# A change to a kernel

A Trainium2 kernel in Tile. Each change is traced through the code before it is run; then its result is given, and at the end why.

## The inputs

From the reference program:

~~~python
D_MODEL = 1024
BATCH = 1
SEQ = 128
DEPTH = 4
DEC_BATCH = 1
DEC_SEQ = 512
PAST_LEN = 128
GRID_W = 64
N_MIXERS = 4
N_FNET = (DEPTH + 3) // 4
N_ATTN = (DEPTH + 2) // 4
N_POOL = (DEPTH + 1) // 4
N_GMLP = DEPTH // 4
N_GROUPS = 4
GROUP_W = D_MODEL // N_GROUPS
HEAD_DIM = 128
N_Q_HEADS = D_MODEL // HEAD_DIM
N_KV_HEADS = 2
Q_PER_KV = N_Q_HEADS // N_KV_HEADS
Q_W = N_Q_HEADS * HEAD_DIM
KV_W = N_KV_HEADS * HEAD_DIM
QKV_W = Q_W + 2 * KV_W
Q_BLOCK = 128
ROPE_THETA = 10000.0
POOL_HALF = (1, 2, 4, 8)
CHUNK = 128
GMLP_W = 2 * D_MODEL
GMLP_GROUPS = 4
GMLP_GW = GMLP_W // GMLP_GROUPS
D_FF = ((8 * D_MODEL // 3 + 127) // 128) * 128
ALPHA = (2 * DEPTH) ** 0.25
BETA = (8 * DEPTH) ** -0.25
LN_EPS = 1e-6
kernel_name = "hybrid_diffusion_prefix_trunk_step"
F32 = jnp.float32
~~~

The reference program's inputs, by name, type and shape:

~~~text
x_prompt: float32 [1, 128, 1024]
x_sample: float32 [1, 512, 1024]
cache_k: float32 [1, 1, 128, 2, 128]
cache_v: float32 [1, 1, 128, 2, 128]
c: float32 [1, 1024]
c_ctx: float32 [1024]
w_mod: float32 [4, 1024, 6144]
b_mod: float32 [4, 6144]
ln_g: float32 [4, 2, 1024]
ln_b: float32 [4, 2, 1024]
ffn_w_up: float32 [4, 1024, 5632]
ffn_conv_w: float32 [4, 3, 2816]
ffn_conv_b: float32 [4, 2816]
ffn_w_down: float32 [4, 2816, 1024]
fnet_w_o: float32 [1, 1024, 1024]
attn_w_qkv: float32 [1, 1024, 1536]
attn_q_norm: float32 [1, 128]
attn_k_norm: float32 [1, 128]
attn_w_o: float32 [1, 1024, 1024]
pool_w: float32 [1, 4, 256, 256]
pool_scale: float32 [1, 1024]
gmlp_w_in: float32 [1, 1024, 4096]
gmlp_b_in: float32 [1, 4096]
gmlp_ln_g: float32 [1, 2048]
gmlp_ln_b: float32 [1, 2048]
gmlp_w_s: float32 [1, 4, 128, 128]
gmlp_b_s: float32 [1, 4, 128]
gmlp_w_o: float32 [1, 2048, 1024]
~~~

## The kernel

This version passes the check below. Parts that the changes do not touch are left out, as marked.

~~~python
import math
import types
from contextlib import ExitStack
import numpy as np
import concourse.bass as bass
import concourse.tile as tile
from concourse import mybir
F32 = mybir.dt.float32
F32R = mybir.dt.float32r
AF = mybir.ActivationFunctionType
ALU = mybir.AluOpType
AX = mybir.AxisListType
D = 1024
NK = 8
TS = 512
TP = 128
T = TS + TP
DEPTH = 4
DFF = 2816
NJ = DFF // 128
ALPHA = (2 * DEPTH) ** 0.25
EPS = 1e-6
EPS_POST = EPS / (ALPHA * ALPHA)
NQ = 8
NKV = 2
POOL_HALF = (1, 2, 4, 8)
NGRP = 4
GMW = 2 * D
HALVES = ((0, 256), (256, 640), (0, 384), (384, 640))
HW = 384
SEGS = (((0, 256, 0),), ((256, 512, 0), (512, 640, 1)), ((0, 384, 0),), ((384, 512, 0), (512, 640, 1)))
FFN_CHUNKS = {None: ((0, 7), (7, 14), (14, 22)), 3: ((0, 6), (6, 11), (11, 15), (15, 22))}
SKEW = {None: 7, 2: 6, 3: 6, 1: 6, 0: 6}
KEEP = {None: 4, (0, 0): 3, (1, 1): 5, (3, 1): 5, (1, 0): 3, (3, 0): 5}
MOD32 = (2, 0)
SPLIT = {None: 6, 3: 11, 2: 4, 1: 7}
SPLIT_POOL = {None: False, 0: 1}
SPLIT_AHEAD = {None: 2, 0: 0}
SPLIT_H = {None: 12, 2: 11, 1: 14, 3: 5, 0: 14}
KEPT = 2
SEVEN = {None: NJ, 3: 7}
HT = T // 2
BG = {None: 1, 0: 0.95}
A_SPLIT = 4
A_AHEAD = 1
LAG = 3
VPRE = ((0, 1), (0, 1), (0,), ())
V_AHEAD = 5
BAND_RANGE = ((0, 136), (120, 264), (248, 392), (376, 512), (512, 640))
BAND_KIND = (0, 1, 1, 2, 3)
LNT = 7
AHEAD = {None: (1, 2), (3, 0, 1): (3, 0), (3, 0, 0): (1, 1), (0, 1, 1): (0, 3), (0, 0, 0): (2, 3), (2, 1, 0): (2, 0), (3, 1, 3): (1, 3), (2, 0, 0): (1, 1), (2, 0, 1): (1, 3), (1, 0, 1): (2, 2), (2, 1, 1): (1, 0)}
AHEAD_L = 4
LN_A = {None: (8, 16, 16, 16, 16, 24, 24, 24, 32, 32, 40, 48, 48, 48, 48, 48, 56, 56, 56, 56), (0, 1): (4, 15, 20, 20, 26, 30, 30, 30, 33, 39, 45, 49, 49, 52, 53, 54, 61, 61, 62, 62), (2, 1): (6, 11, 16, 17, 21, 26, 26, 27, 33, 34, 48, 52, 57, 63, 63, 63, 63, 72, 76, 81), (0, 0): (0, 15, 15, 19, 22, 24, 26, 32, 37, 37, 48, 48, 58, 58, 59, 59, 60, 61, 70, 80), (1, 0): (5, 15, 17, 17, 17, 19, 21, 29, 29, 29, 44, 47, 51, 53, 53, 53, 58, 62, 73, 78), (1, 1): (10, 15, 15, 20, 20, 26, 30, 30, 33, 33, 47, 48, 60, 61, 61, 61, 61, 61, 61, 64), (3, 0): (9, 14, 17, 17, 20, 22, 22, 23, 26, 30, 43, 49, 49, 53, 53, 57, 57, 57, 60, 60), (3, 1): (8, 23, 23, 24, 24, 26, 30, 30, 30, 40, 41, 45, 55, 58, 60, 61, 67, 68, 68, 68)}
LN_B = {None: ((8, 1), (16, 9), (56, 1), (64, 9)), (0, 0): ((0, 1), (12, 9), (51, 1), (65, 9)), (2, 0): ((7, 1), (8, 9), (42, 1), (63, 9)), (1, 0): ((12, 1), (16, 9), (52, 1), (53, 9)), (0, 1): ((2, 1), (15, 9), (58, 1), (63, 9)), (2, 1): ((10, 9), (15, 1), (48, 1), (60, 9)), (3, 0): ((8, 1), (23, 9), (58, 9), (65, 1))}
LN_P = ((4, 1), (16, 1), (22, 4), (23, 3), (24, 1), (38, 2), (44, 2), (45, 1), (51, 1), (52, 3), (54, 1))
V_LNG = 0
V_LNB = V_LNG + DEPTH * 2 * NK
V_BMOD = V_LNB + DEPTH * 2 * NK
V_CW = V_BMOD + DEPTH * 48
V_CB = V_CW + DEPTH * 3 * NJ
V_PS = V_CB + DEPTH * NJ
V_BU = V_PS + NK
V_QG = V_BU + 16
V_KG = V_QG + 1
V_C = V_KG + 1
V_CC = V_C + NK
V_GG = V_CC + NK
V_GB = V_GG + 16
V_N = V_GB + 16
def at(d, key):
    return d.get(key, d[None])
def steps(g, n):
    for _ in range(n):
        next(g, None)
def finish(g):
    while True:
        try:
            next(g)
        except StopIteration as e:
            return e.value
class Kern:
    def __init__(self, ctx, tc, a):
        self.tc, self.nc, self.a = tc, tc.nc, a
        self.n = 0
        P = lambda name, bufs, **kw: ctx.enter_context(tc.tile_pool(name=name, bufs=bufs, **kw))
        self.cp = P("cp", 1)
        self.actp = P("actp", 18)
        self.hlp = P("hlp", 7)
        self.rawp = P("rawp", 4)
        self.tmpp = P("tmpp", 5)
        self.smp = P("smp", 2)
        PS = bass.MemoryType.PSUM
        self.mmp = P("mmp", 4, space=PS)
        self.bcp = P("bcp", 3, space=PS)
        self.stp = P("stp", 1, space=PS)
    def nm(self, s):
        self.n += 1
        return f"{s}{self.n}"
    def act(self, shape=(128, 2, T), dt=F32R):
        return self.actp.tile(list(shape), dt, tag="act", name=self.nm("act"))
    def tmp(self, shape, dt=F32):
        return self.tmpp.tile(list(shape), dt, tag="tmp", name=self.nm("tmp"))
    def raw(self, shape):
        return self.rawp.tile(list(shape), F32, tag="raw", name=self.nm("raw"))
    def small(self, tag, shape, bufs=2):
        return self.smp.tile(list(shape), F32, tag=tag, name=self.nm(tag), bufs=bufs)
    def mm(self, shape=(128, 512)):
        return self.mmp.tile(list(shape), F32, tag="mm", name=self.nm("mm"))
    def bc(self, shape=(128, 512)):
        return self.bcp.tile(list(shape), F32, tag="bc", name=self.nm("bc"))
    def st(self, shape):
        return self.stp.tile(list(shape), F32, tag="st", name=self.nm("st"))
    def load(self, dst, src):
        self.nc.sync.dma_start(dst, src)
    def unit(self, src, shape, e=None, dma=False):
        nc = self.nc
        r = self.raw(shape)
        self.load(r, src)
        hl = self.hlp.tile([128, 2] + list(shape[1:]), F32R, tag="hl", name=self.nm("hl"))
        self.halves(hl, r, e, dma)
        return hl
    def halves(self, hl, r, e=None, dma=False):
        nc = self.nc
        nc.scalar.copy(hl[:, 0], r)
        if dma:
            nc.scalar.activation(hl[:, 1], r, AF.Copy, scale=-1.0)
            nc.gpsimd.dma_start(hl[:, 1].bitcast(F32), r, accum_op=ALU.add)
        else:
            (e or nc.vector).tensor_sub(hl[:, 1], r, hl[:, 0])
    def split(self, dst, src, e=None):
        self.nc.scalar.copy(dst[:, 0], src)
        (e or self.nc.vector).tensor_sub(dst[:, 1], src, dst[:, 0])
    def mm3(self, out, lhs, rhs, start, stop, on=False):
        t = self.nc.tensor
        t.matmul(out, lhs[0], rhs[0], start=start, stop=False, skip_group_check=on)
        t.matmul(out, lhs[0], rhs[1], start=False, stop=False, skip_group_check=on)
        t.matmul(out, lhs[1], rhs[0], start=False, stop=stop, skip_group_check=on)
    def vec(self, col, n=1):
        return self.vecs[:, col:col + n]
    def table(self, f, x):
        self.nc.scalar.activation(self.small("tab", [128, 1]), x.bitcast(F32), f)
    def consts(self):
        nc, a = self.nc, self.a
        cp = self.cp
        self.vecs = cp.tile([128, V_N], F32, name="vecs")
# ... lines 147 to 149 left out
        self.identr = cp.tile([128, 128], F32R, name="identr")
        nc.scalar.copy(self.identr, idt)
        self.ident = self.identr[:, :].bitcast(F32)
        self.onesD = cp.tile([128, 1], F32, name="onesD")
        nc.vector.memset(self.onesD, 1.0 / D)
        self.ones = cp.tile([128, 128], F32, name="ones")
        nc.vector.memset(self.ones, 1.0)
        self.onesH = cp.tile([128, 1], F32, name="onesH")
        nc.vector.memset(self.onesH, 1.0 / 128)
        self.mhalf = cp.tile([128, 8], F32, name="mhalf")
        nc.vector.memset(self.mhalf, -0.5)
        self.x = cp.tile([128, NK, T], F32, name="x")
        self.cond = cp.tile([128, NK, 2], F32, name="cond")
        nc.scalar.activation(self.cond[:, :, 0], self.vec(V_C, NK), AF.Silu)
        nc.scalar.activation(self.cond[:, :, 1], self.vec(V_CC, NK), AF.Silu)
        self.condr = cp.tile([128, NK, 4], F32R, name="condr")
        nc.scalar.copy(self.condr[:, :, 0:2], self.cond)
        nc.vector.tensor_sub(self.condr[:, :, 2:4], self.cond, self.condr[:, :, 0:2])
        self.cbc = self.hlp.tile([128, 2, D], F32, tag="hl", name="cbc")
        nc.vector.memset(self.cbc[:, 0, 0:2], 0.0)
        self.aps = [cp.tile([128, T + 3], F32, name=f"ap{i}") for i in range(2)]
        self.bgq, self.bgf = [], 0.0
        self.mod = [cp.tile([128, 6, NK, 2], F32, name=f"mod{i}") for i in range(DEPTH)]
    def cond_rows(self):
        nc = self.nc
        for g in range(2):
            for i in range(2):
                ps = self.mm()
                for k in range(4):
                    nc.tensor.transpose(ps[:, 128 * k:128 * k + 128], self.cond[:, 4 * i + k, g:g + 1].to_broadcast([128, 128]),
                                        self.ident)
                nc.scalar.copy(self.cbc[:, g, 512 * i:512 * i + 512], ps)
    def mod_post(self, L, ft, n, ps, lo=None):
        nc = self.nc
        ch, kt = divmod(ft, NK)
        dst = self.mod[L][:, ch, kt:kt + n, :]
        nc.vector.tensor_tensor(out=dst, in0=ps, in1=self.vec(V_BMOD + 48 * L + ft, n).unsqueeze(2)
                                .to_broadcast([128, n, 2]), op=ALU.add)
        if lo is not None:
            nc.vector.tensor_add(dst, dst, lo)
        if ch in (1, 4):
            nc.vector.tensor_scalar(out=dst, in0=dst, scalar1=1.0, scalar2=None, op0=ALU.add)
        elif ch in (2, 5):
            nc.vector.tensor_scalar(out=dst, in0=dst, scalar1=1.0 / ALPHA, scalar2=None, op0=ALU.mult)
    def mod_mv(self, fb):
# ... lines 195 to 219 left out
        yield
    def mod_dve(self, L, f0, f1):
        nc = self.nc
        acc = self.small("macc", [128, 16, 2, 2], bufs=1)[:, 0:f1 - f0]
        for f in range(f0, f1):
            r = self.raw([128, D])
            self.load(r, self.a["wmod"][L - 1, f] if L else self.a["wmodg"][f - 40])
            for i in range(2):
                sl = slice(512 * i, 512 * i + 512)
                for g in range(2):
                    nc.vector.scalar_tensor_tensor(out=self.bc(), in0=r[:, sl], scalar=1.0, in1=self.cbc[:, g, sl],
                                                   op0=ALU.mult, op1=ALU.mult, accum_out=acc[:, f - f0, g, i:i + 1])
                yield
        nc.vector.tensor_add(acc[:, :, :, 0], acc[:, :, :, 0], acc[:, :, :, 1])
        for f in range(f0, f1, NK):
            self.mod_post(L, f, NK, acc[:, f - f0:f - f0 + NK, :, 0])
    def bg(self, n):
        self.bgf += n
        n = int(self.bgf)
        self.bgf -= n
        while n > 0 and self.bgq:
            try:
                next(self.bgq[0])
                n -= 1
            except StopIteration:
                self.bgq.pop(0)
    def bg_all(self):
        while self.bgq:
            self.bg(100)
    def m(self, L, ch, kt, g):
        return self.mod[L][:, ch, kt, g:g + 1]
    def sums_new(self, half):
        w = HALVES[half][1] - HALVES[half][0]
        S = types.SimpleNamespace(first=None, last=None, pool=True, nt=w // 128, n=0)
        if w <= 256:
            t = self.tmp([128, 2, w])
            S.s = (t[:, 0], t[:, 1])
        else:
            S.s = (self.tmp([128, w]), self.tmp([128, w]))
        return S
    def sums_add(self, S, z, t=None, scale=None, bias=None, pool=True):
        nc = self.nc
        src, kw = (z, {}) if t is None else (t, dict(scale=scale, bias=bias))
# ... lines 263 to 272 left out
    def sums_end(self, S):
        if S.last is not None:
            (self.nc.gpsimd if S.pool else self.nc.vector).tensor_add(S.s[1], S.s[1], S.last)
            S.last = None
# ... lines 277 to 307 left out
    def centre(self, MU, half, ahead):
        a, b = HALVES[half]
        ts = []
        for k in range(NK + ahead):
            if k < NK:
                t = self.small("lnt", [128, b - a], LNT)
                self.nc.vector.tensor_sub(t, self.x[:, k, a:b], MU)
                ts.append(t)
            if k >= ahead:
                yield k - ahead, ts[k - ahead]
    def ln1(self, t, R, L, which, half, k, S=None):
        nc = self.nc
        a, b = HALVES[half]
        z = self.x[:, k, a:b]
        scale = self.vec(V_LNG + 16 * L + 8 * which + k)
        bias = self.vec(V_LNB + 16 * L + 8 * which + k)
        nc.vector.tensor_mul(t, t, R)
        nc.scalar.activation(z, t, AF.Identity, scale=scale, bias=bias)
        if S is not None:
            self.sums_add(S, z, t, scale, bias, pool=False)
# ... lines 328 to 345 left out
    def late_steps(self, box):
        a, b = HALVES[0]
        for k in range(NK):
            self.split(box["h"][k][:, :, a:b], box["h32"][:, k, :])
            yield
    def late(self, box):
        steps(self.late_steps(box), 99)
    def evac(self, ps, L, ch, m, half, gate=None):
        nc = self.nc
        a, _ = HALVES[half]
        for s0, s1, g in SEGS[half]:
            sc = self.m(L, ch, m, g) if gate is None else gate[:, m, g:g + 1]
            nc.vector.scalar_tensor_tensor(out=self.x[:, m, s0:s1], in0=ps[:, s0 - a:s1 - a], scalar=sc,
                                           in1=self.x[:, m, s0:s1], op0=ALU.mult, op1=ALU.add)
    def project(self, gs, units, L, ch, after, fill=None, halves=(0, 1)):
# ... lines 361 to 364 left out
        for half in halves:
            S = self.sums_new(half)
# ... lines 367 to 386 left out
    def new_h(self):
        return [self.act() for _ in range(NK)]
    def up_mm(self, hs, w, half):
        a, b = HALVES[half]
        ps = self.mm([128, b - a])
        for k in range(NK):
            self.mm3(ps, (w[:, 0, k], w[:, 1, k]), (hs[k][:, 0, a:b], hs[k][:, 1, a:b]), k == 0, k == NK - 1)
        return ps
    def up_mm32(self, h32, w):
        a, b = HALVES[0]
        ps = self.mm([128, b - a])
        for k in range(NK):
            self.nc.tensor.matmul(ps, w[:, k, :], h32[:, k, :], start=k == 0, stop=k == NK - 1)
            if k < NK - 1:
                yield 1
        return ps
    def raw_unit(self, src, shape=(128, NK, 128)):
        r = self.raw(shape)
        self.load(r, src)
        return r
    def ffn_a(self, ap, ps, half):
        nc = self.nc
        if half == 0:
            nc.scalar.copy(ap[:, 1:257], ps)
        else:
            nc.scalar.copy(ap[:, 257:513], ps[:, 0:256])
            nc.scalar.copy(ap[:, 514:642], ps[:, 256:384])
    def ffn_g(self, L, j, ap, bA, bB, neg=False):
        nc = self.nc
        cw = lambda i: self.vec(V_CW + (3 * L + i) * NJ + j)
        if neg:
            c = self.tmp([128, T + 1])
            nc.scalar.activation(c, ap[:, 0:T + 1], AF.Identity, scale=cw(0), bias=self.vec(V_CB + L * NJ + j))
            for i in (1, 2):
                nc.vector.scalar_tensor_tensor(out=c, in0=ap[:, i:i + T + 1], scalar=cw(i), in1=c, op0=ALU.mult, op1=ALU.add)
            nc.scalar.activation(c, c, AF.Gelu_apprx_tanh)
            g = self.tmp([128, T])
            for x, y, ps in ((0, 0, bA), (HT, HT, bB[:, 0:512 - HT]), (512, 513, bB[:, 512 - HT:HT])):
                w = ps.shape[1]
                nc.vector.scalar_tensor_tensor(out=g[:, x:x + w], in0=ps, scalar=-1.0, in1=c[:, y:y + w],
                                               op0=ALU.mult, op1=ALU.mult)
            o = self.act()
            self.split(o, g)
            return o
        c = self.tmp([128, T])
        segs = ((slice(0, 512), 0), (slice(512, 640), 513))
        for sl, o in segs:
            n = sl.stop - sl.start
            nc.scalar.activation(c[:, sl], ap[:, o:o + n], AF.Identity, scale=cw(0), bias=self.vec(V_CB + L * NJ + j))
            for i in (1, 2):
                nc.vector.scalar_tensor_tensor(out=c[:, sl], in0=ap[:, o + i:o + i + n], scalar=cw(i), in1=c[:, sl],
                                               op0=ALU.mult, op1=ALU.add)
        nc.scalar.activation(c, c, AF.Gelu_apprx_tanh)
        g = self.tmp([128, T])
        nc.vector.tensor_mul(g[:, 0:256], c[:, 0:256], bA)
        nc.vector.tensor_mul(g[:, 256:640], c[:, 256:640], bB)
        o = self.act()
        self.split(o, g)
        return o
    def pads(self):
        for ap in self.aps:
            for c in (0, 513, 642):
                self.nc.gpsimd.memset(ap[:, c:c + 1], 0.0)
    def ffn_pre(self, L, box):
# ... lines 451 to 454 left out
        hold, late = at(SPLIT, L), self.late_steps(box)
        split, v = {}, n - hold
        for u in range(n):
            if u % 2 == 0:
                t = self.act([128, 2, 256], F32)
                box["held"].append(t)
            if u >= n - at(SPLIT_H, L):
                steps(late, 2)
            while v < min(n, u + at(SPLIT_AHEAD, L) + 1):
                if v == n - hold:
                    steps(late, 99)
                split[v] = self.unit(a["wup"][L, v], [128, NK, 128], nc.gpsimd if v % 2 and at(SPLIT_POOL, L) else None)
                v += 1
            if u < n - hold:
                ps = yield from self.up_mm32(box["h32"], self.raw_unit(a["wup"][L, u]))
            else:
                w = split.pop(u)
                ps = self.up_mm(box["h"], w, 0)
                if u >= n - KEPT:
                    box["kept"][u] = w
                yield 5
            nc.scalar.copy(t[:, u % 2], ps)
            yield 1
    def ffn(self, L, box, side, after):
# ... lines 479 to 481 left out
        def wu(i):
            return self.unit(a["wup"][L, i], [128, NK, 128])
        def skew():
            for j in range(at(SKEW, L) - 1, -1, -1):
                t = held[j]
                wa, wb = [box["kept"].pop(u) if u in box["kept"] else wu(u) for u in (2 * j, 2 * j + 1)]
                ap = self.aps[j % 2]
                self.ffn_a(ap, t[:, 0], 0)
                self.ffn_a(ap, self.up_mm(hs, wa, 1), 1)
                self.bg(at(BG, L))
                bB = self.up_mm(hs, wb, 1)
                self.bg(at(BG, L))
                gs[j] = self.ffn_g(L, j, ap, t[:, 1], bB)
        def up(j):
            wa, wb = wu(2 * j), wu(2 * j + 1)
            ap = self.aps[j % 2]
            self.ffn_a(ap, self.up_mm(hs, wa, 0), 0)
            self.bg(at(BG, L))
            self.ffn_a(ap, self.up_mm(hs, wa, 1), 1)
            self.bg(at(BG, L))
            bA = self.up_mm(hs, wb, 0)
            self.bg(at(BG, L))
            bB = self.up_mm(hs, wb, 1)
            self.bg(at(BG, L))
            gs[j] = self.ffn_g(L, j, ap, bA, bB)
        def down_unit(k0, k1):
            def f(m):
                w = self.unit(a["wdn"][L, m, :, k0:k1, :], [128, k1 - k0, 128])
                return lambda i: (w[:, 0, i], w[:, 1, i])
            return f
        def down(k0, k1, last, beside=iter(())):
            us = down_unit(k0, k1)
            g = [gs[j] for j in range(k0, k1)]
            if last:
                self.project(g, us, L, 5, after, halves=(2, 3) if L in (1, 3) else (0, 1))
                return
            for m in range(NK):
                w = us(m)
                for half in range(2):
                    x0, x1 = HALVES[half]
                    ps = self.mm([128, x1 - x0])
                    for i in range(k1 - k0):
                        self.mm3(ps, w(i), (g[i][:, 0, x0:x1], g[i][:, 1, x0:x1]), i == 0, i == k1 - k0 - 1)
                    self.evac(ps, L, 5, m, half)
                    self.bg(at(BG, L))
                steps(beside, 1)
        def seven_pre():
            acts = [self.act([128, 2, 2, HT]) for _ in range(3)]
            n1, n2, t3 = [], [], []
            v = nc.vector
            fl = lambda x: x.bitcast(F32)
            A, B = slice(0, HT), slice(HT, T)
            for k in range(4):
                if k < 2:
                    room = [acts[k][:, 0], acts[k][:, 1], acts[2][:, k]]
                else:
                    t = self.hlp.tile([128, 3, 2, HT], F32R, tag="hl", name=self.nm("op"))
                    room = [t[:, i] for i in range(3)]
                up, lo = fl(hs[k][:, :, :]), fl(hs[k + 4][:, :, :])
                w, z = self.tmp([128, 2, HT]), self.tmp([128, 2, HT])
                v.tensor_sub(w, up[:, :, A], up[:, :, B])
                v.tensor_add(w[:, 0], w[:, 0], w[:, 1])
                self.split(room[0], w[:, 0])
                v.tensor_sub(z, lo[:, :, B], up[:, :, B])
                v.tensor_add(z[:, 0], z[:, 0], z[:, 1])
                self.split(room[1], z[:, 0])
                yield
                v.scalar_tensor_tensor(out=z[:, 0], in0=z[:, 0], scalar=-1.0, in1=up[:, 0, A], op0=ALU.mult, op1=ALU.subtract)
                v.tensor_sub(z[:, 0], z[:, 0], up[:, 1, A])
                self.split(room[2], z[:, 0])
                v.scalar_tensor_tensor(out=z[:, 0], in0=z[:, 0], scalar=-1.0, in1=lo[:, 0, A], op0=ALU.mult, op1=ALU.subtract)
                v.tensor_sub(z[:, 0], z[:, 0], lo[:, 1, A])
                self.split(hs[k][:, :, B], z[:, 0])
                for o, r in zip((n1, t3, n2), room):
                    o.append(r)
                yield
            b = lambda k, sl: (hs[k][:, 0, sl], hs[k][:, 1, sl])
            pair = lambda t: (t[:, 0], t[:, 1])
            yield ([b(k, slice(0, HT)) for k in range(4)], [b(k + 4, slice(0, HT)) for k in range(4)],
                   [pair(t) for t in n2], [pair(t) for t in n1], [pair(t) for t in t3],
                   [b(k + 4, slice(HT, T)) for k in range(4)], [b(k, slice(HT, T)) for k in range(4)])
        def up7(j, ops):
            v = nc.vector
            ra, rb = self.raw_unit(a["wup"][L, 2 * j]), self.raw_unit(a["wup"][L, 2 * j + 1])
            new = lambda n=8: self.hlp.tile([128, 2, n, 128], F32R, tag="hl", name=self.nm("hl"))
            a1, a2, b1, b2 = ra[:, 0:4], ra[:, 4:8], rb[:, 0:4], rb[:, 4:8]
            S = self.hlp.tile([128, 16, 128], F32, tag="hl", name=self.nm("sums"))
            v.tensor_add(S[:, 4:8], b1, b2)
            v.tensor_add(S[:, 0:4], a1, b1)
            v.tensor_add(S[:, 8:12], a1, S[:, 4:8])
            v.tensor_add(S[:, 12:16], a2, S[:, 8:12])
            wA, wB, wC, wD = new(), new(), new(), new(4)
            self.halves(wA, ra, dma=True)
            self.halves(wB, S[:, 8:16])
            self.halves(wC, S[:, 0:8])
            self.halves(wD, b2)
            X, Y, Z = self.mm([128, HT]), self.mm([128, HT]), self.bc([128, HT])
            def prod(ps, w, k0, rhs, first):
                for k in range(4):
                    self.mm3(ps, (w[:, 0, k0 + k], w[:, 1, k0 + k]), rhs[k], first and k == 0, k == 3, not first)
            def keep(ps):
                t = self.small("lnt", [128, HT], LNT)
                nc.scalar.copy(t, ps)
                return t
            ap = self.aps[j % 2]
            prod(X, wA, 0, ops[0], True)
            r1 = keep(X)
            prod(Y, wA, 4, ops[1], True)
            v.tensor_add(ap[:, 1:1 + HT], r1, Y)
            self.bg(at(BG, L))
            prod(X, wB, 0, ops[2], False)
            r2 = keep(X)
            prod(Z, wC, 4, ops[3], True)
            m5 = keep(Z)
            self.bg(at(BG, L))
            prod(X, wC, 0, ops[4], False)
            v.tensor_add(m5, m5, X)
            prod(Z, wB, 4, ops[5], False)
            v.tensor_add(ap[:, 1 + HT:513], r2[:, 0:512 - HT], Z[:, 0:512 - HT])
            v.tensor_add(ap[:, 514:642], r2[:, 512 - HT:HT], Z[:, 512 - HT:HT])
            self.bg(at(BG, L))
            prod(X, wD, 0, ops[6], False)
            self.bg(at(BG, L))
            gs[j] = self.ffn_g(L, j, ap, X, m5, neg=True)
        if L == 0:
            self.bgq.append(self.mod_dve(0, 40, 48))
        ops = None
        pend = None
        for ci, (k0, k1) in enumerate(at(FFN_CHUNKS, L)):
            if ci == 0:
                skew()
            for j in range(max(k0, at(SKEW, L)), k1):
                if j >= at(SEVEN, L):
                    up7(j, ops)
                else:
                    up(j)
                side(j)
                if pend is not None and j == k0:
                    pre7 = seven_pre() if j + 1 == at(SEVEN, L) else iter(())
                    down(*pend, False, pre7)
                    ops = next(pre7, ops)
                    pend = None
            pend = (k0, k1)
        self.bg_all()
        down(*pend, True)
    def boundary(self, L, which, box, pre=None):
        def ln(half, S):
# ... lines 629 to 632 left out
            MU, R = next(st)
            yield
            if L == DEPTH - 1 and which == 1:
                a, b = HALVES[half]
                for k, t in self.centre(MU, half, AHEAD_L):
# ... lines 638 to 642 left out
            if half in (0, 2):
                if which == 1 and nL == 2:
                    box["hf"] = [self.act([128, 2, T], F32) for _ in range(NK // 2)]
                else:
                    box["h"] = self.new_h()
                    box["h32"] = self.hlp.tile([128, NK, 256], F32, tag="hl", name=self.nm("h32"))
            S = self.sums_new(half)
# ... lines 650 to 655 left out
            MU, R = next(st)
# ... lines 657 to 660 left out
        def after(half, S):
            g = ln(half, S)
            if half in (0, 2):
                return g
            sched = list(LN_P if half == 3 else at(LN_B, (L, which)))
            n = 0
            for i, w in enumerate(pre(box) if pre is not None else ()):
                n += w
                while sched and sched[0][0] <= n:
                    steps(g, sched.pop(0)[1])
            steps(g, 99)
        return after
    def fnet(self, after):
        nc, a = self.nc, self.a
        def mods(*fbs):
            for fb in fbs:
                yield from self.mod_mv(fb)
# ... lines 678 to 699 left out
        F = [self.unit(a["dft_t"][:, 2 * i:2 * i + 2, :], [128, 2, 512]) for i in range(2)]
# ... lines 701 to 725 left out
        def feat(g):
            Ag = A.pop(g)
            for lt in range(2):
                ls = slice(128 * lt, 128 * lt + 128)
                out = self.tmp([128, T])
                P, Q = self.mm(), self.mm()
# ... lines 732 to 754 left out
        CS = self.unit(a["dft_c"], [128, 2, 2, 256])
# ... lines 756 to 770 left out
        def us(m):
            w = self.unit(a["wfo"][m], [128, NK, 128])
            return lambda i: (w[:, 0, i], w[:, 1, i])
        self.project(o, us, 0, 2, after, lambda: steps(m69, 2))
    def attention_pre(self, box):
        nc, a = self.nc, self.a
        kq = [self.act([128, 2, T], F32) for _ in range((NKV + NQ) // 2)]
        msq = self.smp.tile([128, NKV + NQ, 5], F32, tag="msq", name="msq", bufs=1)
        inv = self.smp.tile([128, NKV + NQ, 5], F32, tag="rq", name="rq", bufs=1)
# ... lines 780 to 782 left out
        def flush():
            while pend:
                i, x0, x1, sq = pend.pop(0)
                n = (x1 - x0) // 128
                st = self.mm([128, 3])
                for t in range(n):
                    nc.tensor.matmul(st[:, t:t + 1], sq[:, 128 * t:128 * t + 128], self.onesH, start=True, stop=True)
                nc.vector.tensor_scalar(out=msq[:, i, x0 // 128:x1 // 128], in0=st[:, 0:n], scalar1=EPS, scalar2=None,
                                        op0=ALU.add)
        def head(i, half, ps):
            x0, x1 = HALVES[half]
            flush()
            sq = self.tmp([128, HW])[:, 0:x1 - x0]
            nc.scalar.activation(sq, ps, AF.Square)
            nc.scalar.activation(dst(i)[:, x0:x1], ps, AF.Identity, scale=self.vec(V_KG if i < NKV else V_QG))
            pend.append((i, x0, x1, sq))
        V = self.hlp.tile([128, 2, 4, 256], F32R, tag="hl", name="V")
        kp, vp = self.aps[0][:, 0:256].rearrange("p (a b) -> p a b", a=2), self.aps[0][:, 256:512]
        def vals(t, ps):
            if t < 4:
                self.split(V[:, :, t, :], ps)
            else:
                nc.scalar.copy(vp, ps)
                self.load(a["new_v"], vp)
# ... lines 807 to 834 left out
    def attention(self, box, after):
# ... lines 836 to 840 left out
        ninv = self.smp.tile([128, NQ, 5], F32, tag="ninv", name="ninv", bufs=1)
# ... lines 842 to 847 left out
        Vc = self.rawp.tile([128, 2, 256], F32R, tag="raw", name="Vc")
        self.split(Vc, cr[:, 1])
        K = []
        def rope(x):
            t = self.tmp([128, TS])
            for p in (0, 32, 64, 96):
                q = p ^ 32
                self.load(t[p:p + 32, :], x[q:q + 32, 0:TS])
            nc.vector.tensor_mul(t, t, sin)
            nc.gpsimd.tensor_mul(x[:, 0:TS], x[:, 0:TS], cos)
            nc.vector.tensor_add(x[:, 0:TS], x[:, 0:TS], t)
        def finish(i):
            nc.gpsimd.tensor_tensor(out=inv[:, i, :], in0=msq[:, i, :], in1=self.mhalf[:, 0:5], op=ALU.pow)
            x = dst(i)
            if i < NKV:
                R = [self.mm(), self.mm([128, 128])]
# ... lines 864 to 885 left out
        def vtile(t):
            ps = self.mm([128, 256])
            for k in range(NK):
                sl = slice(128 * t, 128 * t + 128)
                self.mm3(ps, (hs[k][:, 0, sl], hs[k][:, 1, sl]), (wv[k // 4][:, 0, k % 4], wv[k // 4][:, 1, k % 4]),
                         k == 0, k == NK - 1)
            flush()
            vals(t, ps)
# ... lines 894 to 929 left out
        def inv_sums(h, i):
            k = 256 * ((2 * h + i) % 2)
            return self.aps[1][:, k:k + 256]
# ... lines 933 to 970 left out
        def q_split(h):
            oh = self.act()
            self.split(oh[:, :, 0:TS], dst(NKV + h)[:, 0:TS])
            o.append(oh)
# ... lines 975 to 991 left out
        def us(m):
            w = self.unit(a["wao"][m], [128, NK, 128])
            return lambda i: (w[:, 0, i], w[:, 1, i])
        self.table(AF.Gelu_apprx_tanh, o[NQ - 1][:, 1, T - 1:T])
        self.project(o, us, 1, 2, after)
    def pool_pre(self, box):
# ... lines 998 to 1000 left out
        gate = self.smp.tile([128, NK, 2], F32, tag="pgate", name="pgate", bufs=1)
# ... lines 1002 to 1009 left out
        def hw(ts):
            for i in range(2):
                for t in ts:
                    ps = self.mm()
                    for gi in range(2):
                        for kt in range(2):
                            nc.tensor.matmul(ps[:, 256 * gi:256 * gi + 256], box["hf"][2 * i + gi][:, kt, 128 * t:128 * t + 128],
                                             w[i][:, gi, kt, :], start=(gi == 0 and kt == 0), stop=(gi == 1 and kt == 1))
                    nc.scalar.copy(u[t][:, 512 * i:512 * i + 512], ps)
                    yield 4
        def mix(half):
            x0, x1 = HALVES[half]
            S = self.sums_new(half)
            for m in range(NK):
                ps = self.mm([128, x1 - x0])
                nc.tensor.matmul(ps, zero[:, 0:128], zero[:, 0:x1 - x0], start=True, stop=False)
                for t in range(5):
                    lo, hi = BAND_RANGE[t]
# ... lines 1028 to 1040 left out
        S = yield from mix(0)
        for _ in self.after[2, 0](0, S):
            yield 2
    def pool(self, box, after):
        hw, mix = box["pool"]
        finish(hw((3, 4)))
        after(1, finish(mix(1)))
    def gmlp_pre(self, box):
# ... lines 1049 to 1052 left out
        def vt(f, t):
            return v0[f][:, t, :] if f < 2 else v[f // 2][:, t, 128 * (f % 2):128 * (f % 2) + 128]
        stats = self.tmp([128, 5, 9, 6])
        def v_post(fb, t, ps, bias):
            z = self.tmp([128, 512])
            nc.vector.tensor_add(z, ps, bias)
            for f, i, n in (((0, 0, 1), (1, 1, 1), (2, 2, 2)) if fb == 0 else ((4 * fb, 0, 2), (4 * fb + 2, 2, 2))):
                d = vt(f, t) if n == 1 else v[f // 2][:, t, :]
                nc.scalar.activation(d, z[:, 128 * i:128 * i + 128 * n], AF.Gelu_apprx_tanh)
                nc.vector.bn_stats(stats[:, t, (f + 2) // 2 if f > 1 else f, :], d)
        def v_bias(fb):
            bias = self.tmp([128, 512])
            self.load(bias, a["gbc"][:, fb])
            return bias
        last = max(fb for fb in range(4) if VPRE[fb])
        late, kept = self.late_steps(box), []
        for fb, ts in enumerate(VPRE):
# ... lines 1070 to 1072 left out
            for i in range(4):
                split = fb == last
                if fb == last - 1:
                    steps(late, 2)
                while len(kept) < min(4, 4 * (fb - last) + i + 1 + V_AHEAD):
                    kept.append(self.unit(a["wgv"][last, len(kept)], [128, 2, 512]))
                w = kept[i] if split else self.raw_unit(a["wgv"][fb, i], [128, 2, 512])
                for k in (2 * i, 2 * i + 1):
                    for t in ts:
                        sl = slice(128 * t, 128 * t + 128)
                        if split:
                            h = box["h"][k]
                            self.mm3(ps[t], (h[:, 0, sl], h[:, 1, sl]), (w[:, 0, k % 2], w[:, 1, k % 2]), k == 0, k == NK - 1)
# ... lines 1086 to 1093 left out
        box["v"] = vt, v, stats, v_post, v_bias
    def gmlp(self, box, after):
        nc, a = self.nc, self.a
        hs = box["h"]
        vt, v, stats, v_post, v_bias = box["v"]
        last, kept = box["kept"]
        for fb in sorted(range(4), key=lambda i: i != last):
            w = kept if fb == last else [self.unit(a["wgv"][fb, i], [128, 2, 512]) for i in range(4)]
            bias = v_bias(fb)
            for t in range(len(VPRE[fb]), 5):
                sl = slice(128 * t, 128 * t + 128)
                ps = self.mm()
                for k in range(NK):
                    self.mm3(ps, (hs[k][:, 0, sl], hs[k][:, 1, sl]), (w[k // 2][:, 0, k % 2], w[k // 2][:, 1, k % 2]),
                             k == 0, k == NK - 1)
                v_post(fb, t, ps, bias)
        mv = self.smp.tile([128, 5, 2], F32, tag="vmv", name="vmv", bufs=1)
        rv = self.smp.tile([128, 5], F32, tag="vrv", name="vrv", bufs=1)
        for t in range(5):
            nc.vector.bn_aggr(mv[:, t, :], stats[:, t])
        nc.vector.tensor_scalar(out=rv, in0=mv[:, :, 1], scalar1=EPS, scalar2=None, op0=ALU.add)
        rv2 = self.smp.tile([128, 5], F32, tag="vrv2", name="vrv2", bufs=1)
        nc.gpsimd.tensor_tensor(out=rv2, in0=rv, in1=self.mhalf[:, 0:5], op=ALU.pow)
# ... lines 1117 to 1120 left out
        ps = self.mm([128, 4, 128])
        nc.tensor.matmul(ps, self.ones, wsT, start=True, stop=True)
        wsum = self.tmp([128, 4, 128])
        nc.scalar.copy(wsum, ps)
        gs = []
        def chain(k0, k1, last):
            g = gs[k0:k1]
            def us2():
                box = {}
                def us(m):
                    if k1 - k0 == 8:
                        w = self.unit(a["wgo"][m // 2, :, m % 2, k0:k1, :], [128, 8, 128])
                        return lambda i: (w[:, 0, i], w[:, 1, i])
                    if m % 2 == 0 or m // 2 not in box:
                        box[m // 2] = self.unit(a["wgo"][m // 2, :, :, k0:k1, :], [128, 2, k1 - k0, 128])
                    w = box[m // 2]
                    return lambda i: (w[:, 0, m % 2, i], w[:, 1, m % 2, i])
                return us
            us = us2()
            if last:
                self.project(g, us, 3, 2, after)
                return
            for m in range(NK):
                w = us(m)
                for half in range(2):
                    x0, x1 = HALVES[half]
                    ps = self.mm([128, x1 - x0])
                    for i in range(k1 - k0):
                        self.mm3(ps, w(i), (g[i][:, 0, x0:x1], g[i][:, 1, x0:x1]), i == 0, i == k1 - k0 - 1)
                    self.evac(ps, 3, 2, m, half)
        early = [self.hlp.tile([128, 2, T], F32R, tag="hl", name=self.nm("g")) for _ in range(3)]
        for t in early:
            nc.scalar.copy(t[:, 0, 0:2], self.identr[:, 0:2])
        bounds = {4: (0, 4), 8: (4, 8), 16: (8, 16)}
        for f in range(16):
            gr = f // 4
            xf = self.tmp([128, 5, 128])
            for t in range(5):
                nc.vector.tensor_scalar(out=xf[:, t, :], in0=vt(f, t), scalar1=mv[:, t, 0:1], scalar2=rv2[:, t:t + 1],
                                        op0=ALU.subtract, op1=ALU.mult)
            wu = self.unit(a["wgu"][f], [128, NK, 128])
            u = self.tmp([128, T])
            for half in range(2):
                x0, x1 = HALVES[half]
                ps = self.up_mm(hs, wu, half)
                nc.scalar.activation(u[:, x0:x1], ps, AF.Gelu_apprx_tanh, bias=self.vec(V_BU + f))
            s1, s2 = self.mm([128, 4, 128]), self.mm([128, 1, 128])
            for t in range(5):
                dst = s1[:, t, :] if t < 4 else s2[:, 0, :]
                nc.tensor.matmul(dst, xf[:, t, :], wsT[:, gr, :], start=True, stop=True)
            c = self.small("lnt", [128, 1, 128], LNT)
            nc.vector.scalar_tensor_tensor(out=c, in0=wsum[:, gr:gr + 1, :], scalar=self.vec(V_GB + f), in1=bsb[:, gr:gr + 1, :],
                                           op0=ALU.mult, op1=ALU.add)
            g32 = self.tmp([128, 5, 128])
            for d, ps, n in ((g32[:, 0:4, :], s1, 4), (g32[:, 4:5, :], s2, 1)):
                nc.vector.scalar_tensor_tensor(out=d, in0=ps, scalar=self.vec(V_GG + f), in1=c.to_broadcast([128, n, 128]),
                                               op0=ALU.mult, op1=ALU.add)
            gf = g32.rearrange("p a b -> p (a b)")
            nc.vector.tensor_mul(gf, gf, u)
            hl = early[f - 1] if 1 <= f < 4 else self.act()
            self.split(hl, gf)
            gs.append(hl)
            if f + 1 in bounds:
                chain(*bounds[f + 1], f == 15)
    def build(self):
        self.consts()
        boxes = {(L, w): {} for L in range(DEPTH) for w in range(2)}
        pre = {(L, 0): lambda b, L=L: self.ffn_pre(L, b) for L in range(DEPTH)}
        pre.update({(0, 1): self.attention_pre, (1, 1): self.pool_pre, (2, 1): self.gmlp_pre})
        self.after = {k: self.boundary(*k, boxes[k], pre.get(k)) for k in boxes}
        for L in range(DEPTH):
            if L == 0:
                self.fnet(self.after[L, 0])
            else:
                [None, self.attention, self.pool, self.gmlp][L](boxes[L - 1, 1], self.after[L, 0])
            def side(j, nxt=L + 1, L=L):
                if j == 7 and nxt < DEPTH:
                    self.bgq += [self.mod_dve(nxt, 16 * i, 16 * i + 16) for i in range(3)]
            self.ffn(L, boxes[L, 0], side, self.after[L, 1])
def _c(a):
    return np.ascontiguousarray(a)
def _fm(a):
    a = a.reshape(a.shape[:-1] + (a.shape[-1] // 128, 128))
    return np.moveaxis(a, -1, 0)
# ... lines 1205 to 1207 left out
    def dft_seq(n):
        k = np.arange(n)
        ang = 2 * np.pi * (np.outer(k, k) % n) / n
        c, s = np.cos(ang) / np.sqrt(n), np.sin(ang) / np.sqrt(n)
        return np.concatenate([c[:, :n // 2 + 1], s[:, 1:n // 2]], 1)
# ... lines 1213 to 1241 left out
def _layout(i):
# ... lines 1243 to 1255 left out
    def wtiles(w):
        kk, mm = w.shape
        return w.reshape(kk // 128, 128, mm // 128, 128).transpose(2, 1, 0, 3)
    up = np.stack([wtiles(w) for w in i["ffn_w_up"]])
    f["wup"] = np.stack([up[:, :NJ], up[:, NJ:]], 2).reshape(DEPTH, 2 * NJ, 128, NK, 128)
    f["wdn"] = np.stack([wtiles(w) for w in i["ffn_w_down"]])
    f["wfo"] = wtiles(i["fnet_w_o"][0])
# ... lines 1263 to 1278 left out
_OUTS = {"y": (128, NK, T), "new_k": (2, 128, 128), "new_v": (128, 256)}
def kernel(**inputs):
# ... lines 1281 to 1286 left out
    for n, v in ins.items():
        arrays[f"in_{n}"] = v
        aps[n] = nc.dram_tensor(f"in_{n}", v.shape, F32, kind="ExternalInput").ap()
    for n, s in _OUTS.items():
        aps[n] = nc.dram_tensor(f"out_{n}", s, F32, kind="ExternalOutput").ap()
# ... lines 1292 to 1299 left out
~~~

## The check

Each version is built for the chip and then run in the instruction-level simulator with its race detector on. The run must end, and the outputs must be finite and agree with the reference within bounds. A version can fail by a data race, a semaphore race, a deadlock, NaN or inf, wrong values, a read of memory that it has not written, or a refusal by the build. The simulator fills memory that was never written with NaN and refuses most reads of bytes that still belong to an earlier tile. Tile gives a tile its slot at its first write; tiles of one tag take their slots in the order in which the code first writes them, while other ready work may be reordered; a deadlock over slots is found when the kernel is built.

## Change 1, to the kernel above

~~~diff
--- before.py
+++ after.py
@@ -29,7 +29,7 @@
 HALVES = ((0, 256), (256, 640), (0, 384), (384, 640))
 HW = 384
 SEGS = (((0, 256, 0),), ((256, 512, 0), (512, 640, 1)), ((0, 384, 0),), ((384, 512, 0), (512, 640, 1)))
-FFN_CHUNKS = {None: ((0, 7), (7, 14), (14, 22)), 3: ((0, 6), (6, 11), (11, 15), (15, 22))}
+FFN_CHUNKS = {None: ((0, 7), (7, 14), (14, 22)), 2: ((0, 6), (6, 11), (11, 15), (15, 22)), 3: ((0, 6), (6, 11), (11, 15), (15, 22))}
 SKEW = {None: 7, 2: 6, 3: 6, 1: 6, 0: 6}
 KEEP = {None: 4, (0, 0): 3, (1, 1): 5, (3, 1): 5, (1, 0): 3, (3, 0): 5}
 MOD32 = (2, 0)
@@ -38,9 +38,10 @@
 SPLIT_AHEAD = {None: 2, 0: 0}
 SPLIT_H = {None: 12, 2: 11, 1: 14, 3: 5, 0: 14}
 KEPT = 2
-SEVEN = {None: NJ, 3: 7}
+SEVEN = {None: NJ, 2: 7, 3: 7}
 HT = T // 2
-BG = {None: 1, 0: 0.95}
+BG = {None: 1, 0: 1.12}
+BG_SEVEN, BG_DOWN, BG_GMLP = 0.36, 0.42, 1.5
 A_SPLIT = 4
 A_AHEAD = 1
 LAG = 3
@@ -523,32 +524,40 @@
                     for i in range(k1 - k0):
                         self.mm3(ps, w(i), (g[i][:, 0, x0:x1], g[i][:, 1, x0:x1]), i == 0, i == k1 - k0 - 1)
                     self.evac(ps, L, 5, m, half)
-                    self.bg(at(BG, L))
+                    self.bg(at(BG, L) if at(SEVEN, L) == NJ else BG_DOWN)
                 steps(beside, 1)
         def seven_pre():
             acts = [self.act([128, 2, 2, HT]) for _ in range(3)]
+            hl = self.hlp.tile([128, 3, 2, HT], F32R, tag="hl", name=self.nm("op"))
             n1, n2, t3 = [], [], []
             v = nc.vector
             fl = lambda x: x.bitcast(F32)
             A, B = slice(0, HT), slice(HT, T)
+            def pair(d, x):
+                nc.scalar.copy(d[0], x)
+                v.tensor_sub(d[1], x, d[0])
             for k in range(4):
                 if k < 2:
-                    room = [acts[k][:, 0], acts[k][:, 1], acts[2][:, k]]
+                    room = [(t[:, 0], t[:, 1]) for t in (acts[k][:, 0], acts[k][:, 1], acts[2][:, k])]
+                elif k == 2:
+                    room = [(hl[:, i, 0], hl[:, i, 1]) for i in range(3)]
                 else:
-                    t = self.hlp.tile([128, 3, 2, HT], F32R, tag="hl", name=self.nm("op"))
-                    room = [t[:, i] for i in range(3)]
+                    room = [tuple(self.smp.tile([128, HT], F32R, tag="lnt", name=self.nm("op"), bufs=LNT) for _ in range(2))
+                            for _ in range(2)]
+                    t = self.tmp([128, 2, HT], F32R)
+                    room.append((t[:, 0], t[:, 1]))
                 up, lo = fl(hs[k][:, :, :]), fl(hs[k + 4][:, :, :])
                 w, z = self.tmp([128, 2, HT]), self.tmp([128, 2, HT])
                 v.tensor_sub(w, up[:, :, A], up[:, :, B])
                 v.tensor_add(w[:, 0], w[:, 0], w[:, 1])
-                self.split(room[0], w[:, 0])
+                pair(room[0], w[:, 0])
                 v.tensor_sub(z, lo[:, :, B], up[:, :, B])
                 v.tensor_add(z[:, 0], z[:, 0], z[:, 1])
-                self.split(room[1], z[:, 0])
+                pair(room[1], z[:, 0])
                 yield
                 v.scalar_tensor_tensor(out=z[:, 0], in0=z[:, 0], scalar=-1.0, in1=up[:, 0, A], op0=ALU.mult, op1=ALU.subtract)
                 v.tensor_sub(z[:, 0], z[:, 0], up[:, 1, A])
-                self.split(room[2], z[:, 0])
+                pair(room[2], z[:, 0])
                 v.scalar_tensor_tensor(out=z[:, 0], in0=z[:, 0], scalar=-1.0, in1=lo[:, 0, A], op0=ALU.mult, op1=ALU.subtract)
                 v.tensor_sub(z[:, 0], z[:, 0], lo[:, 1, A])
                 self.split(hs[k][:, :, B], z[:, 0])
@@ -556,9 +565,8 @@
                     o.append(r)
                 yield
             b = lambda k, sl: (hs[k][:, 0, sl], hs[k][:, 1, sl])
-            pair = lambda t: (t[:, 0], t[:, 1])
             yield ([b(k, slice(0, HT)) for k in range(4)], [b(k + 4, slice(0, HT)) for k in range(4)],
-                   [pair(t) for t in n2], [pair(t) for t in n1], [pair(t) for t in t3],
+                   n2, n1, t3,
                    [b(k + 4, slice(HT, T)) for k in range(4)], [b(k, slice(HT, T)) for k in range(4)])
         def up7(j, ops):
             v = nc.vector
@@ -574,7 +582,7 @@
             self.halves(wA, ra, dma=True)
             self.halves(wB, S[:, 8:16])
             self.halves(wC, S[:, 0:8])
-            self.halves(wD, b2)
+            self.halves(wD, b2, dma=True)
             X, Y, Z = self.mm([128, HT]), self.mm([128, HT]), self.bc([128, HT])
             def prod(ps, w, k0, rhs, first):
                 for k in range(4):
@@ -588,20 +596,20 @@
             r1 = keep(X)
             prod(Y, wA, 4, ops[1], True)
             v.tensor_add(ap[:, 1:1 + HT], r1, Y)
-            self.bg(at(BG, L))
+            self.bg(BG_SEVEN)
             prod(X, wB, 0, ops[2], False)
             r2 = keep(X)
             prod(Z, wC, 4, ops[3], True)
             m5 = keep(Z)
-            self.bg(at(BG, L))
+            self.bg(BG_SEVEN)
             prod(X, wC, 0, ops[4], False)
             v.tensor_add(m5, m5, X)
             prod(Z, wB, 4, ops[5], False)
             v.tensor_add(ap[:, 1 + HT:513], r2[:, 0:512 - HT], Z[:, 0:512 - HT])
             v.tensor_add(ap[:, 514:642], r2[:, 512 - HT:HT], Z[:, 512 - HT:HT])
-            self.bg(at(BG, L))
+            self.bg(BG_SEVEN)
             prod(X, wD, 0, ops[6], False)
-            self.bg(at(BG, L))
+            self.bg(BG_SEVEN)
             gs[j] = self.ffn_g(L, j, ap, X, m5, neg=True)
         if L == 0:
             self.bgq.append(self.mod_dve(0, 40, 48))
@@ -1097,6 +1105,7 @@
         hs = box["h"]
         vt, v, stats, v_post, v_bias = box["v"]
         last, kept = box["kept"]
+        self.bgq += [self.mod_dve(3, 8 * i, 8 * i + 8) for i in (2, 3, 4)]
         for fb in sorted(range(4), key=lambda i: i != last):
             w = kept if fb == last else [self.unit(a["wgv"][fb, i], [128, 2, 512]) for i in range(4)]
             bias = v_bias(fb)
@@ -1107,6 +1116,7 @@
                     self.mm3(ps, (hs[k][:, 0, sl], hs[k][:, 1, sl]), (w[k // 2][:, 0, k % 2], w[k // 2][:, 1, k % 2]),
                              k == 0, k == NK - 1)
                 v_post(fb, t, ps, bias)
+                self.bg(BG_GMLP)
         mv = self.smp.tile([128, 5, 2], F32, tag="vmv", name="vmv", bufs=1)
         rv = self.smp.tile([128, 5], F32, tag="vrv", name="vrv", bufs=1)
         for t in range(5):
@@ -1164,6 +1174,7 @@
                 x0, x1 = HALVES[half]
                 ps = self.up_mm(hs, wu, half)
                 nc.scalar.activation(u[:, x0:x1], ps, AF.Gelu_apprx_tanh, bias=self.vec(V_BU + f))
+                self.bg(BG_GMLP / 2)
             s1, s2 = self.mm([128, 4, 128]), self.mm([128, 1, 128])
             for t in range(5):
                 dst = s1[:, t, :] if t < 4 else s2[:, 0, :]
@@ -1180,6 +1191,8 @@
             hl = early[f - 1] if 1 <= f < 4 else self.act()
             self.split(hl, gf)
             gs.append(hl)
+            if f == 15:
+                self.bg_all()
             if f + 1 in bounds:
                 chain(*bounds[f + 1], f == 15)
     def build(self):
@@ -1195,7 +1208,9 @@
                 [None, self.attention, self.pool, self.gmlp][L](boxes[L - 1, 1], self.after[L, 0])
             def side(j, nxt=L + 1, L=L):
                 if j == 7 and nxt < DEPTH:
-                    self.bgq += [self.mod_dve(nxt, 16 * i, 16 * i + 16) for i in range(3)]
+                    self.bgq += [self.mod_dve(nxt, 16 * i, 16 * i + 16) for i in range(3 if nxt < 3 else 1)]
+                if j == 7 and L == 0:
+                    self.bgq.append(self.mod_dve(3, 40, 48))
             self.ffn(L, boxes[L, 0], side, self.after[L, 1])
 def _c(a):
     return np.ascontiguousarray(a)
~~~

### Trace

1. The diff, hunk by hunk.
- Constants: `FFN_CHUNKS[2]` and `SEVEN[2]` copy layer 3's entries. `BG[0]` becomes 1.12; `BG_SEVEN`, `BG_DOWN` and `BG_GMLP` are new.
- `down`: the `bg` rate in layers 2 and 3.
- `seven_pre`: three `act` tiles, one `hl` tile, four `lnt` tiles and one `tmp` tile replace three `act` and two `hl`. A local `pair` replaces `self.split`, and the result lists hold tuples.
- `up7`: `wD` takes the DMA-accumulate path; `bg` rates change.
- `gmlp`: three 8-row `mod_dve(3, ...)` jobs run beside it, using `raw`, `bc`, `macc` and `cbc` (an `hl` slot), with `bg_all` at f == 15.
- `side`: layer 3's modulation is divided among three places.

2. Coverage of `mod[3]`. Rows 40..47 are queued in layer 0, rows 0..15 in layer 2, and i = 2, 3, 4 of `8 * i` give 16..23, 24..31, 32..39 in gmlp. All 48 rows are written once. The source `wmod[L - 1, f]` is `wmod[2, 40..47]` for the early job, the same rows the old range reached. For an 8-row job `acc` is `[:, 0:8]`, every (f, g, i) column gets an `accum_out`, and `mod_post` is called once at f0 with 8 rows. `macc` has one buffer, and `bg` runs `bgq[0]` to its end before the next job starts, so only one is live.

3. Is each channel of `mod[3]` written in code before its reader?
- Channels 0 and 1 serve the norm before layer 3: `bg_all()` stands before layer 2's last `down`.
- Channel 2 (rows 16..23) is read first by `evac(ps, 3, 2, m, half)` in `chain(0, 4)` at f = 3. The value phase has 3 + 3 + 4 + 5 = 15 tiles (`VPRE` lengths 2, 2, 1, 0), so 15 * 1.5 = 22.5 steps. The first job has 8 * 2 = 16 yields, and the next call runs its `mod_post` at no charge. It is finished before the f loop starts.
- Channels 3 and 4 are finished by `bg_all()` under `f == 15` at the latest, ahead of the last `chain` and its boundary.
- Channel 5 is finished by layer 0's `bg_all()`.

4. Layer 0's own channel 5. `mod_dve(0, 40, 48)` needs 16 steps before the first `down`. Skew gives 6 * 2 calls, up(6) and up(7) give 8, so 20 * 1.12 = 22 steps. Done in time.

5. Loop shape in layer 2. SKEW is 6 and chunk 0 is (0, 6), so `range(6, 6)` is empty. At j = 6, `up(6)` runs, then `pend` is (0, 6), j == k0 and j + 1 == 7, so `seven_pre` goes to `down`. The 8 passes over m take 8 steps; the generator yields twice for each of four k, also 8. `next(pre7, ops)` returns the operand tuple. `up7(7)` is the first use. The old half of `hs[k]` overwritten through `B` has no later plain reader in that FFN, since skew and up(6) were written earlier.

6. `seven_pre` contents. `zip((n1, t3, n2), room)` appends tuples; the final yield passes n2, n1, t3 bare, and `mm3` indexes `rhs[k][0]` and `[1]`. For k < 2, `acts[k][:, 0]` is [128, 2, HT], so `t[:, 0]` is [128, HT]. For k = 2, `hl[:, i, 0]` is [128, HT]. `pair` writes d[0] on ScalarE, then reads it on VectorE into d[1], as `split` did. No shape disagrees.

7. `act` slots, 18. At j = 6: 8 hs, 6 gs, gs[6], 3 operand tiles = 18. At j = 11: 8 + 3 + 6 = 17. At j = 21: 8 + 3 + 7 = 18. At the boundary, 7 gs and 8 new h tiles make 15. It fits.

8. `hl` slots, 7. `cbc` now lives until gmlp. In layer 2's `up7`: cbc, one operand tile, S, wA, wB, wC, wD = 7. Does the next `up7` block? Its S waits for the previous S, which is read only by the VectorE sums and the `halves` of wB and wC; its wA waits for matmuls already earlier in order. No cycle. In layer 3 cbc is gone.

9. `lnt` slots, 7. Four are held by k = 3 operands and three remain for r1, r2, m5. The next iteration's r1 takes r1's slot after `v.tensor_add(ap[:, 1:1 + HT], r1, Y)`; m5 waits for the previous `ffn_g`, which depends only on earlier work. Size 320 * 4 = 1280 bytes is under the existing 384 * 4. `tmp`: one held, then w and z, or c and g: three live of 5. The held operands' last reads are in up7(21), before the last project asks for sums.

10. `raw` (4) and `bc` (3). A suspended `mod_dve` holds one raw; ra and rb make three, and the fourth serves the next load. Z is one bc; each discarded product takes another and frees it at once. Tile keeps two live PSUM tiles in separate banks. `stop` and `start=False` pairs on X and Z are unchanged.

11. `halves(wD, b2, dma=True)`. `hl[:, 1]` is [128, 4, 128] and so is `rb[:, 4:8]`; both are float32 after the bitcast. The Trainium skill says accumulate during DMA belongs to GpSimd and that an accumulating DMA must be ordered against other accesses of its bytes. The issuer is `nc.gpsimd`, and the ScalarE write before it and the matmul after it name the same tile bytes, so Tile orders them.

12. Could cbc starve the stretch around gmlp? At boundary (2, 1) KEEP is 4: cbc, 4 kept, h32 and one moving unit make 7 on a natural reading, with `project` partly unseen. In `gmlp_pre`, cbc, h32 and 4 kept weights make 6. In gmlp, cbc and three `early` tiles make 4, leaving 3 for `wu` and `wgo` units used one at a time. The homes of `v0`, `wsT` and `bsb` are in omitted lines. If `v0` sat in `hl`, the fourth kept weight would wait for h32, whose readers do not need that weight, so that alone makes no cycle. cbc is past its last read before the last chain, where KEEP is 5.

13. Values. Layer 2 now uses the seven-product form that layer 3 already uses with the same splits; `ap` pads at 0, 513 and 642 are already read by layer 2's plain path, and `ffn_g(neg=True)` reads columns 0..642, all covered. The added rounding should be small, but the bound is not printed.

14. Weighing. No fault is established. The riskiest change is cbc's longer life among the 7 `hl` slots; the count of exactly 7 in `up7`, reached because only one `hl` operand tile remains, closes it there. Remaining doubt is a slot deadlock through omitted holders in gmlp. The forecast is a pass.

Verdict before the run: it passes the check (chance of passing: 79 in 100).

### Result

The version passed the check. It also gave the right result on a Trainium2 chip.

## Why change 1 passed

A near version read memory that it had not written, or went out of bounds:

~~~text
RuntimeError: Attempt to read data for sbuf tensor mod3_110 (id: 22) accessed memory that's uninitialized
~~~

From that version to this one:

~~~diff
--- before.py
+++ after.py
@@ -41,5 +41,5 @@
 SEVEN = {None: NJ, 2: 7, 3: 7}
 HT = T // 2
-BG = {None: 1, 0: 0.95}
+BG = {None: 1, 0: 1.12}
 BG_SEVEN, BG_DOWN, BG_GMLP = 0.36, 0.42, 1.5
 A_SPLIT = 4
@@ -1210,6 +1210,6 @@
                 if j == 7 and nxt < DEPTH:
                     self.bgq += [self.mod_dve(nxt, 16 * i, 16 * i + 16) for i in range(3 if nxt < 3 else 1)]
-                elif j == 7:
-                    self.bgq.append(self.mod_dve(L, 40, 48))
+                if j == 7 and L == 0:
+                    self.bgq.append(self.mod_dve(3, 40, 48))
             self.ffn(L, boxes[L, 0], side, self.after[L, 1])
 def _c(a):
~~~

The risk is program order around `mod[3]`. Tile orders a read only after writes already traced, so a `mod_dve` job left in `bgq` protects nothing. Channel 5 (rows 40 to 47) is first read in layer 3 by `self.evac(ps, L, 5, m, half)` inside `down(0, 6)`. With `FFN_CHUNKS[3]` and a skew of 6 that `down` runs at j = 6, after `side(6)` and before `side(7)`.

The near version queued the rows with `elif j == 7: self.bgq.append(self.mod_dve(L, 40, 48))`. The branch is taken only where `nxt < DEPTH` is false, at L = 3. Nothing had written channel 5 at j = 6. The message names `mod3_110` as uninitialized; the reading instruction is not printed, and is likely that `evac`. The deciding rule, write before read in code order, comes from the code; the message shows the check.

Here `if j == 7 and L == 0` queues `mod_dve(3, 40, 48)` three layers earlier, and layer 0's `bg_all()` drains it. The `BG` hunk only changes pace. The original kernel queued rows 0 to 47 for layer 3 in layer 2 and drained them there. The other channels hold too: gmlp's 15 value tiles give at least 22 steps, the job for channel 2 (8 rows, 16 steps) ends within them, and `bg_all()` at f == 15 covers channels 3 and 4.

The trace in hindsight. The forecast was right. Step 3 decided it, with step 2's row coverage: "Channel 5 is finished by layer 0's `bg_all()`" is exactly what the near version lacked. Recounts agree: 8 + 6 + 1 + 3 = 18 `act` slots at j = 6, 7 `hl` slots in layer 2's `up7`, 3 free `lnt` slots, and 20 calls giving 22 steps in layer 0. Step 12 rested on left-out lines and guessed at the homes of `v0`, `wsT` and `bsb`; step 13 left the printed-nowhere bound open. The result settles both doubts: the build found no slot deadlock, and the values passed in the simulator and on the chip.

To carry over. When deferred generator jobs that fill a table are moved between layers, find for each channel the first reader in code order and check that the job is queued and drained before it, counting which loop index triggers the queueing and which triggers the read.
